# A change to a kernel

A Trainium2 kernel in Tile. Each change is traced through the code before it is run; then its result is given, and at the end why.

## The inputs

From the reference program:

~~~python
D_MODEL = 1024
BATCH = 1
SEQ = 1024
DEPTH = 2
DEC_BATCH = 1
DEC_SEQ = 64
PAST_LEN = 1024
CHUNK = 64
N_EVEN = (DEPTH + 1) // 2
N_ODD = DEPTH // 2
D_POOL = D_MODEL // 2
POOL_WINDOWS = (2, 4, 8, 16)
N_POOL_GROUPS = len(POOL_WINDOWS)
POOL_GROUP = D_POOL // N_POOL_GROUPS
POOL_STATE = max(POOL_WINDOWS) - 1
D_RNN = D_MODEL // 2
N_RNN_BLOCKS = 8
RNN_BLOCK = D_RNN // N_RNN_BLOCKS
CONV_WIDTH = 4
RG_C = 8.0
HEAD_DIM = 64
N_Q_HEADS = D_MODEL // HEAD_DIM
N_KV_HEADS = 4
GROUP = N_Q_HEADS // N_KV_HEADS
WINDOW = 128
N_MEM = 256
N_MEM_HEADS = 4
MEM_HEAD_DIM = D_MODEL // N_MEM_HEADS
D_FF = 4 * D_MODEL
EPS = 1e-6
NEG_INF = -1e30
kernel_name = 'hybrid_stream_pool_rglru_swa_step'
~~~

The reference program's inputs, by name, type and shape:

~~~text
x_prompt: float32 [1, 1024, 1024]
x_sample: float32 [1, 64, 1024]
state_pool: float32 [1, 1, 15, 512]
state_conv: float32 [1, 1, 3, 512]
state_lru: float32 [1, 1, 512]
cache_swa_k: float32 [1, 1, 128, 4, 64]
cache_swa_v: float32 [1, 1, 128, 4, 64]
cache_mem_k: float32 [2, 1, 256, 4, 256]
cache_mem_v: float32 [2, 1, 256, 4, 256]
mem_prompt: float32 [1, 256, 1024]
norm_mix: float32 [2, 1024]
norm_cross: float32 [2, 1024]
norm_mem: float32 [2, 1024]
norm_mlp: float32 [2, 1024]
norm_final: float32 [1024]
w_in_even: float32 [1, 1024, 1536]
conv_w: float32 [1, 4, 512]
conv_b: float32 [1, 512]
w_rg_a: float32 [1, 8, 64, 64]
b_rg_a: float32 [1, 512]
w_rg_x: float32 [1, 8, 64, 64]
b_rg_x: float32 [1, 512]
rg_lambda: float32 [1, 512]
pool_w: float32 [1, 4, 128, 128]
pool_scale: float32 [1, 512]
w_out_even: float32 [1, 1024, 1024]
w_qkv_odd: float32 [1, 1024, 1536]
attn_sinks: float32 [1, 16]
w_o_odd: float32 [1, 1024, 1024]
w_mq: float32 [2, 1024, 1024]
w_mk: float32 [2, 1024, 1024]
w_mv: float32 [2, 1024, 1024]
w_mo: float32 [2, 1024, 1024]
w_up: float32 [2, 1024, 4096]
w_down: float32 [2, 4096, 1024]
~~~

## The kernel

This version passes the check below. Parts that the changes do not touch are left out, as marked.

~~~python
from contextlib import ExitStack
import concourse.bass as bass
import concourse.tile as tile
from concourse import mybir
from concourse.masks import make_identity
F32 = mybir.dt.float32
F32R = mybir.dt.float32r
AF = mybir.ActivationFunctionType
OP = mybir.AluOpType
AX = mybir.AxisListType
D = 1024
KC = D // 128
NT1 = 512
NT2 = 576
T = NT1 + NT2
WIDTH = (NT1, NT2)
START = (0, NT1)
BLOCKS = (((0, 512),), ((0, 288), (288, 288)))
NFF = 32
EPS = 1e-6
NCOL = 9
G_MIX, G_CROSS, G_MEM, G_MLP, G_FIN = 0, 2, 4, 6, 8
V_CONVW, V_CONVB, V_BA, V_BX, V_LAM, V_PSC, V_SCONV, V_SLRU, V_SPOOL = 0, 4, 5, 6, 7, 8, 9, 12, 13
NV = 28
RW = (512, 580)
HALVES = [range(4), range(4, 8)]
U11, U21, U22, T1, T2, T3, T4, U12 = range(8)
S1, S2, S3, S4 = range(4)
SEVEN = [
# ... lines 30 to 37 left out
TH = T // 2
def body(ctx, tc, I, O):
    nc = tc.nc
    act, dve, pool, pe = nc.scalar, nc.vector, nc.gpsimd, nc.tensor
    PSUM = bass.MemoryType.PSUM
    def dram(t, offset, ap):
        return bass.AP(tensor=t.tensor, offset=t.offset + offset, ap=ap)
    def f32(ap):
        return ap.bitcast(F32)
    const = ctx.enter_context(tc.tile_pool(name="const", bufs=1))
    xpool = ctx.enter_context(tc.tile_pool(name="xp", bufs=1))
    wst = ctx.enter_context(tc.tile_pool(name="wst", bufs=3))
    wpp = ctx.enter_context(tc.tile_pool(name="wpp", bufs=3))
    hpp = ctx.enter_context(tc.tile_pool(name="hpp", bufs=8))
    nrm = ctx.enter_context(tc.tile_pool(name="nrm", bufs=1))
    scr = ctx.enter_context(tc.tile_pool(name="scr", bufs=1, space=bass.MemoryType.DRAM))
    ps_mm = ctx.enter_context(tc.tile_pool(name="ps_mm", bufs=2, space=PSUM))
    ps_s = ctx.enter_context(tc.tile_pool(name="ps_s", bufs=4, space=PSUM))
    ps_t = ctx.enter_context(tc.tile_pool(name="ps_t", bufs=2, space=PSUM))
    def bank(p, tag):
        return p.tile([128, 512], F32, tag=tag, name=tag)
    def mm_bank():
        return bank(ps_mm, "mm")
    def s_bank():
        return bank(ps_s, "s")
    def t_bank():
        return bank(ps_t, "t")
    def cols(w, c0, n, k0=0, nk=KC):
        ncols = w.shape[-1]
        return [(slice(0, 128), None, dram(w, k0 * 128 * ncols + c0, [[ncols, 128], [128 * ncols, nk], [1, n]]))]
    def q_cols(w, p, g):
        ncols = w.shape[-1]
        return [(slice(0, 128), h, dram(w, (8 * p + 4 * h + g) * 64, [[ncols, 128], [128 * ncols, KC], [1, 64]]))
                for h in range(2)]
    def o_rows(w, n):
        ncols = w.shape[-1]
        out = []
        for h in range(2):
            for p in range(2):
                src = dram(w, (8 * p + 4 * h) * 64 * ncols + n * 128, [[ncols, 64], [64 * ncols, 4], [1, 128]])
                out.append((slice(64 * h, 64 * h + 64), p, src))
        return out
# ... lines 80 to 86 left out
    def plan_dense(w, order, tag):
        for n in order:
            plan.append(((tag, n), "n", cols(w, n * 128, 128)))
    IN_ORDER = [4, 8, 0, 5, 9, 1, 6, 10, 2, 7, 3, 11]
    def plan_cross(l):
        for s in range(2):
            plan_dense(I["w_mq"][l], range(8), ("mq", l, s))
            plan_dense(I["w_mo"][l], range(8), ("mo", l, s))
# ... lines 95 to 99 left out
                def quarter(c, r):
                    return dram(w, (4 * g + r) * 128 * D + c * 512, [[D, 128], [256 * D, 2], [1, 512]])
# ... lines 102 to 117 left out
    sums = [[scr.tile([128, 2, 2, 512], F32, name=f"sums{l}_{g}") for g in range(8)] for l in range(2)]
# ... lines 119 to 133 left out
    class Weights:
        def __init__(self):
            self.loaded, self.split, self.used = 0, 0, 0
            self.stage, self.tiles = {}, {}
            self.staged, self.more = 0, None
            self.stop, self.room = stops[0], 3
            self.turn = 0
        def load(self):
            if self.loaded >= self.stop or self.staged >= self.room:
                return False
            key, kind, pieces = plan[self.loaded][:3]
            self.staged += 1
            st = wst.tile([128, 1024], F32, tag="st", name="st")
            for rows, part, src in pieces:
                if kind == "n":
                    dst = st.rearrange("p (k n) -> p k n", n=128)
                elif kind == "d":
                    dst = st.rearrange("p (k n) -> p k n", n=256)
                elif kind == "s":
                    dst = st.rearrange("p (k n) -> p k n", n=512)
                elif kind == "q":
                    dst = st.rearrange("p (k h n) -> p k h n", h=2, n=64)[:, :, part]
                else:
                    dst = st.rearrange("p (q k n) -> p q k n", q=2, n=128)[rows, part]
                nc.sync.dma_start(dst, src)
            if kind == "s":
                self.combine(st, *plan[self.loaded][3:])
            self.stage[self.loaded] = st
            self.loaded += 1
            return True
        def combine(self, st, more, keep):
            for op, src in more:
# ... lines 166 to 168 left out
                for i in range(2):
                    if tag == "sx":
                        t = self.more.tile([128, 512], F32, tag=f"sx{i}", name=f"sx{i}", bufs=1)
                    else:
                        t = nrm.tile([128, NT2], F32, tag=tag if tag == "rb" else ("ss", "sq")[i], name="sx",
# ... lines 174 to 185 left out
        def do_split(self):
            st = self.stage.pop(self.split)
            key, kind = plan[self.split][:2]
            if kind == "s" and key[3] < 5:
                wt = self.more.tile([128, 2, 1024], F32R, tag="wd", name="wd", bufs=5)
            else:
                wt = wpp.tile([128, 2, 1024], F32R, tag="wp", name="wp")
            act.activation(wt[:, 0], st, AF.Copy)
            dve.tensor_tensor(wt[:, 1], st, f32(wt[:, 0]), OP.subtract)
            self.tiles[self.split] = wt
            self.staged -= 1
            self.split += 1
        def ahead(self, n=2):
            while self.split < min(self.used + n, self.stop):
                while self.load():
                    pass
                if plan[self.split][1] == "s" and self.more is None:
                    return
                self.do_split()
            while self.load():
                pass
        def resume(self, l, room):
            self.stop, self.room = (stops + [len(plan)])[l + 1], room
        def get(self, key):
            assert plan[self.used][0] == key, (plan[self.used][0], key)
            if self.used not in self.tiles:
                self.ahead()
            wt = self.tiles.pop(self.used)
            self.used += 1
            n = {"d": 256, "s": 512}.get(plan[self.used - 1][1], 128)
            return wt.rearrange("p a (k n) -> p a k n", n=n)
    W = Weights()
    def product(ps, small, big, in_order=False):
        terms = small + big
        for i, (a, b) in enumerate(terms):
            m = pe.matmul(ps, a, b, start=i == 0, stop=i == len(terms) - 1)
            if in_order:
                tc.keep_in_program_order(m)
    def dense(ps, wt, c0, nk, rhs, order=None):
        terms = []
        for ks in order or [range(nk)]:
            small, big = [], []
            for k in ks:
                h, l = rhs(k)
                wh, wl = wt[:, 0, k, c0:c0 + 128], wt[:, 1, k, c0:c0 + 128]
                small += [(wl, h), (wh, l)]
                big.append((wh, h))
            terms += small + big
        product(ps, terms, [])
    def split(h, l, src, on_act=True):
        if on_act:
            act.activation(h, src, AF.Copy)
        else:
            dve.tensor_copy(h, src)
        dve.tensor_tensor(l, src, f32(h), OP.subtract)
    class Pair:
        def __init__(self, whole=True):
            self.h, self.l = [], []
            if whole:
                self.more()
                self.more()
        def more(self):
            self.h.append(hpp.tile([128, 4, NT2], F32R, tag="hp", name="hpH"))
            self.l.append(hpp.tile([128, 4, NT2], F32R, tag="hp", name="hpL"))
        def at(self, c, c0=0, n=None, rows=slice(0, 128)):
            n = NT2 - c0 if n is None else n
            return (self.h[c // 4][rows, c % 4, c0:c0 + n], self.l[c // 4][rows, c % 4, c0:c0 + n])
        def rhs(self, c0, n):
            return lambda k: self.at(k, c0, n)
    ident = const.tile([128, 128], F32, name="ident")
    make_identity(nc, ident)
    ones = const.tile([128, 1], F32, name="ones")
    dve.memset(ones, 1.0)
    mhalf = const.tile([128, 8], F32, name="mhalf")
    dve.memset(mhalf, -0.5)
    gcol = const.tile([128, KC, NCOL], F32, name="gcol")
    vcol = const.tile([128, 4, NV], F32, name="vcol")
    sink = const.tile([128, 2, 8], F32, name="sink")
    nsink = const.tile([128, 2, 8], F32, name="nsink")
    x = [[xpool.tile([128, WIDTH[s]], F32, name=f"x{s}_{c}") for c in range(KC)] for s in range(2)]
    class Norm:
        def __init__(self, s, g, pair=True, plain=False):
            self.s, self.g, self.plain = s, g, plain
            self.n = WIDTH[s]
            self.rc = self.rb = None
            self.count = 0
            self.pair = Pair() if pair and not plain else None
            self.out = None if pair else [hpp.tile([128, 4, NT2], F32, tag="hp", name="yT") for _ in range(2)]
            if pair or plain:
                self.ss = nrm.tile([128, NT2], F32, tag="ss", name="ss", bufs=1)
            else:
                self.ss = hpp.tile([128, 4, NT2], F32, tag="hp", name="ssT")[:, 0]
        def chunk(self, c):
            xc, n = x[self.s][c], self.n
            g = gcol[:, c, self.g:self.g + 1]
            if self.plain:
                pass
            elif self.pair is not None:
                h, l = self.pair.at(c, 0, n)
                act.activation(h, xc, AF.Copy, scale=g)
                dve.scalar_tensor_tensor(l, xc, g, f32(h), OP.mult, OP.subtract)
            else:
                act.activation(self.out[c // 4][:, c % 4, :n], xc, AF.Copy, scale=g)
            self.count += 1
            if self.count == 1:
                act.activation(self.ss[:, :n], xc, AF.Square)
            else:
                sq = nrm.tile([128, NT2], F32, tag="sq", name="sq", bufs=1)
                act.activation(sq[:, :n], xc, AF.Square)
                dve.tensor_tensor(self.ss[:, :n], self.ss[:, :n], sq[:, :n], OP.add)
        def columns(self, bank=t_bank):
            if self.rc is not None:
                return
            n = self.n
            nb = (n + 127) // 128
            ps = bank()
            for b in range(nb):
                m = min(128, n - 128 * b)
                pe.matmul(ps[:m, b:b + 1], self.ss[:, 128 * b:128 * b + m], ones, start=True, stop=True)
            self.rc = nrm.tile([128, 8], F32, tag="rc", name="rc", bufs=2)
            rc = self.rc
            for m, b0, b1 in ((128, 0, 4), (64, 4, nb)):
                if b1 > b0:
                    dve.tensor_scalar(rc[:m, b0:b1], ps[:m, b0:b1], 1.0 / D, EPS, op0=OP.mult, op1=OP.add)
                    pool.tensor_tensor(rc[:m, b0:b1], rc[:m, b0:b1], mhalf[:m, b0:b1], OP.pow)
        def rows(self, bank=t_bank):
            if self.rb is not None:
                return
            self.columns(bank)
            n = self.n
            self.rb = nrm.tile([128, NT2], F32, tag="rb", name="rb", bufs=2)
            ps = bank()
            for b in range(4):
                pe.transpose(ps[:, 128 * b:128 * b + 128], self.rc[:, b:b + 1].to_broadcast([128, 128]), ident)
            act.activation(self.rb[:, :512], ps, AF.Copy)
            if n > 512:
                ps = bank()
                pe.transpose(ps[:, :64], self.rc[:64, 4:5].to_broadcast([64, 128]), ident[:64, :64])
                act.activation(self.rb[:, 512:n], ps[:, :64], AF.Copy)
    def load_vectors(p):
        v1 = p.tile([NCOL, D], F32, name="v1")
        for i, nm in ((G_MEM, "norm_mem"), (G_MIX, "norm_mix"), (G_CROSS, "norm_cross"), (G_MLP, "norm_mlp")):
            pool.dma_start(v1[i:i + 2], I[nm])
        pool.dma_start(v1[G_FIN:G_FIN + 1], I["norm_final"][None, :])
        v2 = p.tile([NV, 512], F32, name="v2")
# ... lines 331 to 334 left out
        raw = p.tile([128, 16], F32, name="sinks")
# ... lines 336 to 341 left out
        ps = t_bank()
        for c in range(KC):
            pe.transpose(ps[:, c * NCOL:(c + 1) * NCOL], v1[:, c * 128:(c + 1) * 128], ident[:NCOL, :NCOL])
        dve.tensor_copy(gcol.rearrange("p a b -> p (a b)"), ps[:, :KC * NCOL])
        ps = t_bank()
        for c in range(4):
            pe.transpose(ps[:, c * NV:(c + 1) * NV], v2[:, c * 128:(c + 1) * 128], ident[:NV, :NV])
        dve.tensor_copy(vcol.rearrange("p a b -> p (a b)"), ps[:, :4 * NV])
    def load_x(s):
# ... lines 351 to 353 left out
        for b in range(4):
            if b % 2 == 0:
                t = hpp.tile([128, 4, NT2], F32, tag="hp", name="xn").rearrange("p a b -> p (a b)")
            nat.append(t[:, b % 2 * D:b % 2 * D + D])
            pool.dma_start(nat[b], xp[START[s] + 128 * b:START[s] + 128 * b + 128, :])
        if s:
            t = hpp.tile([128, 4, NT2], F32, tag="hp", name="xn").rearrange("p a b -> p (a b)")
            nat.append(t[:, :D])
            pool.dma_start(nat[4][:64], xs)
        yield
        for c in range(KC):
            ps = t_bank()
            for b in range(4):
                pe.transpose(ps[:, 128 * b:128 * b + 128], nat[b][:, c * 128:(c + 1) * 128], ident)
            act.activation(x[s][c][:, :512], ps, AF.Copy)
            if s:
                ps = s_bank()
                pe.transpose(ps[:, :64], nat[4][:64, c * 128:(c + 1) * 128], ident[:64, :64])
                dve.tensor_copy(x[s][c][:, 512:], ps[:, :64])
            yield
    kvd = {}
    def memory_load(p):
        mn = p.tile([128, 2, D], F32, name="memn")
        gm = p.tile([2, D], F32, name="memg")
        nc.sync.dma_start(gm, I["norm_mem"])
        nc.sync.dma_start(mn[:, 0], I["mem_prompt"][0, :128])
        W.load()
        nc.sync.dma_start(mn[:, 1], I["mem_prompt"][0, 128:])
        W.load()
        ps = t_bank()
        for c in range(KC):
            pe.transpose(ps[:, 2 * c:2 * c + 2], gm[:, c * 128:(c + 1) * 128], ident[:2, :2])
        gT = p.tile([128, KC, 2], F32, name="memgT")
        dve.tensor_copy(gT.rearrange("p a b -> p (a b)"), ps[:, :2 * KC])
        banks = [t_bank(), t_bank(), s_bank(), s_bank()]
        for b in range(2):
            for c in range(KC):
                at = 256 * (c % 2) + 128 * b
                pe.transpose(banks[c // 2][:, at:at + 128], mn[:, b, c * 128:(c + 1) * 128], ident)
        return mn, banks, gT
    def factors(p, mn):
        ms = p.tile([128, 2], F32, name="mems")
        junk = hpp.tile([128, 4, NT2], F32, tag="hp", name="junk").rearrange("p a b -> p (a b)")[:, :D]
        for b in range(2):
            act.activation(junk, mn[:, b], AF.Square, accum_out=ms[:, b:b + 1])
        dve.tensor_scalar(ms, ms, 1.0 / D, EPS, op0=OP.mult, op1=OP.add)
        pool.tensor_tensor(ms, ms, mhalf[:, :2], OP.pow)
        rb = p.tile([128, 256], F32, name="memrb")
        ps = mm_bank()
        for b in range(2):
            pe.transpose(ps[:, 128 * b:128 * b + 128], ms[:, b:b + 1].to_broadcast([128, 128]), ident)
        act.activation(rb, ps[:, :256], AF.Copy)
        return ms, rb
    def memory_kv(p, mn, banks, gT):
        mT = p.tile([128, KC, 256], F32, name="memT")
        for l in range(2):
            mh = p.tile([128, KC, 256], F32R, tag="mh", name="mh", bufs=1)
            ml = p.tile([128, KC, 256], F32R, tag="ml", name="ml", bufs=1)
            for c in range(KC):
                g = gT[:, c, l:l + 1]
                src = mT[:, c] if l else banks[c // 2][:, 256 * (c % 2):256 * (c % 2) + 256]
                act.activation(mh[:, c], src, AF.Copy, scale=g)
                dve.scalar_tensor_tensor(ml[:, c], src, g, f32(mh[:, c]), OP.mult, OP.subtract)
                if l == 0 and c % 2:
                    dve.tensor_copy(mT[:, c - 1:c + 1].rearrange("p a b -> p (a b)"), banks[c // 2])
            if l == 0:
                ms, rb = factors(p, mn)
            for j in range(4):
                kT = p.tile([128, 2, 256], F32, tag="kT", name="kT", bufs=2)
                nat = p.tile([128, 2, 256], F32, tag="mnat", name="mnat", bufs=3)
                for c in range(2):
                    wt = W.get(("mk", l, 2 * j + c))
                    ps = mm_bank()
                    dense(ps[:, :256], wt, 0, KC, lambda k: (mh[:, k], ml[:, k]))
                    dve.tensor_tensor(kT[:, c], ps[:, :256], rb, OP.mult)
                    W.ahead()
                pt = t_bank()
                for m in range(2):
                    for c in range(2):
                        pe.transpose(pt[:, (2 * m + c) * 128:(2 * m + c + 1) * 128], kT[:, c, m * 128:(m + 1) * 128],
                                     ident)
                act.activation(nat.rearrange("p a b -> p (a b)"), pt, AF.Copy)
                pool.dma_start(O["mem_k_p"][l, 0, :, j, :].rearrange("(m p) d -> p m d", p=128), nat)
                kvd[l, 0, j] = scr.tile([128, 2, 256], F32, name=f"kT{l}_{j}")
                pool.dma_start(kvd[l, 0, j], kT)
                nat = p.tile([128, 2, 256], F32, tag="mnat", name="mnat", bufs=3)
                pv = [s_bank(), s_bank()]
                for i in range(2):
                    wt = W.get(("mv", l, j, i))
                    for b in range(2):
                        for k in range(4):
                            h, lo = (t[:, 4 * i + k, b * 128:b * 128 + 128] for t in (mh, ml))
                            terms = ((lo, wt[:, 0, k]), (h, wt[:, 1, k]), (h, wt[:, 0, k]))
                            for t, (x_, w_) in enumerate(terms):
                                pe.matmul(pv[b][:, :256], x_, w_, start=i + k + t == 0, stop=i + k + t == 6)
                    W.ahead()
                for b in range(2):
                    act.activation(nat[:, b], pv[b][:, :256], AF.Copy, scale=ms[:, b:b + 1])
                pool.dma_start(O["mem_v_p"][l, 0, :, j, :].rearrange("(m p) d -> p m d", p=128), nat)
                kvd[l, 1, j] = scr.tile([128, 2, 256], F32, name=f"v{l}_{j}")
                pool.dma_start(kvd[l, 1, j], nat)
                yield
    class Mixer:
        def __init__(self, p, queue):
            self.p, self.queue, self.owner = p, queue, {}
            self.y, self.jobs, self.open = [None, None], [[], []], [True, False]
            pwH = p.tile([128, 4, 128], F32R, name="pwH")
            pwL = p.tile([128, 4, 128], F32R, name="pwL")
            st = hpp.tile([128, 4, NT2], F32, tag="hp", name="gst")[:, :, :128]
# ... lines 463 to 466 left out
            for gi, nm in enumerate(("w_rg_a", "w_rg_x")):
                gH = p.tile([128, 4, 128], F32R, name=f"gwH{gi}")
                gL = p.tile([128, 4, 128], F32R, name=f"gwL{gi}")
                st = hpp.tile([128, 4, NT2], F32, tag="hp", name="gst")[:, :, :128]
# ... lines 471 to 476 left out
            self.inv = p.tile([128, 16], F32, name="inv")
            pool.iota(self.inv, pattern=[[1, 16]], base=1, channel_multiplier=0, allow_small_or_imprecise_dtypes=True)
            self.invc = p.tile([128, 4, 16], F32, name="invc")
# ... lines 480 to 483 left out
            self.tail_x = p.tile([128, 4, 3], F32, name="tail_x")
            self.tail_p = p.tile([128, 4, 15], F32, name="tail_p")
            self.tail_h = p.tile([128, 4], F32, name="tail_h")
            self.state = p.tile([128, 2, 4, 19], F32, name="state")
        def decay(self):
            p = self.p
            lam = vcol[:, :, V_LAM]
            t = p.tile([128, 8, 4], F32, name="dec")
# ... lines 492 to 494 left out
            dve.tensor_scalar(pos, pos, 0.0, None, op0=OP.max)
            act.activation(e, ab, AF.Exp, scale=-1.0)
            dve.tensor_scalar(z, e, 2.0, None, op0=OP.add)
            dve.reciprocal(z, z)
# ... lines 499 to 506 left out
            self.c8 = p.tile([128, 2, 4], F32, name="c8")
            dve.tensor_scalar(self.c8[:, 0], s, -8.0, None, op0=OP.mult)
            dve.tensor_scalar(self.c8[:, 1], s, 8.0, None, op0=OP.mult)
        def pieces(self, s):
            return ((0, 512, 0),) if s == 0 else ((0, 512, 0), (512, 64, 1))
        def scaled(self, dst, pad, s, b, ps, rb):
            b0, bn = b
            for o, n, q in self.pieces(s):
                lo, hi = max(o, b0), min(o + n, b0 + bn)
                if lo < hi:
                    at = lo + pad * (q + 1)
                    dve.tensor_tensor(dst[:, at:at + hi - lo], ps[:, lo - b0:hi - b0], rb[:, lo:hi], OP.mult)
        def tile_of(self, tag, width, job):
            old = self.owner.setdefault(tag, [])
            while len(old) >= 2 and not old[-2].done:
                self.queue.step()
            old.append(job)
            return self.p.tile([128, width], F32, tag=tag, name=tag, bufs=2)
        def project(self, s, norm):
            rb = None
            for idx, n in enumerate(IN_ORDER):
# ... lines 528 to 558 left out
        def out_pair(self, s):
            if self.y[s] is None:
                self.y[s] = Pair()
            return self.y[s]
        def gap(self, s, t, pad):
            return [(t[:, o + pad * q:o + pad * q + n], o, n) for o, n, q in self.pieces(s)]
        def rnn_chunk(self, s, c, U, job):
# ... lines 566 to 576 left out
            xc = p.tile([128, 580], F32, tag="xc", name="xc", bufs=1)
# ... lines 578 to 584 left out
            xh = p.tile([128, 580], F32R, tag="xh", name="xh", bufs=1)
            xl = p.tile([128, 580], F32R, tag="xl", name="xl", bufs=1)
# ... lines 587 to 590 left out
            for gi, nm in enumerate("ri"):
                g = p.tile([128, 580], F32, tag="gate" + nm, name="gate" + nm, bufs=1)
# ... lines 593 to 600 left out
            a = p.tile([128, 580], F32, tag="a", name="a", bufs=1)
            t = p.tile([128, 580], F32, tag="t", name="t", bufs=1)
# ... lines 603 to 611 left out
            h = p.tile([128, 580], F32, tag="h", name="h", bufs=1)
# ... lines 613 to 624 left out
            G = job.gate
# ... lines 626 to 635 left out
        def pool_chunk(self, s, g, U):
            p = self.p
            if s == 0:
                L = 527
                dve.memset(U[:, 0:15], 0.0)
                dve.tensor_copy(self.tail_p[:, g], U[:, 512:527])
            else:
                L = 606
# ... lines 644 to 648 left out
            for k in range(g + 1):
                nxt = p.tile([128, 606], F32, tag=f"A{k % 2}", name=f"A{k % 2}", bufs=1)
# ... lines 651 to 656 left out
            d = p.tile([128, NT2], F32, tag="d", name="d", bufs=1)
# ... lines 658 to 666 left out
            dh = p.tile([128, 580], F32R, tag="xh", name="dh", bufs=1)
            dl = p.tile([128, 580], F32R, tag="xl", name="dl", bufs=1)
# ... lines 669 to 683 left out
        def states(self):
            p = self.p
            for q, suffix in ((0, "p"), (1, "s")):
                ps = t_bank()
                for c in range(4):
                    pe.transpose(ps[:19, c * 128:(c + 1) * 128], self.state[:, q, c], ident)
                o = p.tile([19, 512], F32, tag="so", name="so", bufs=1)
                act.activation(o, ps[:19], AF.Copy)
                pool.dma_start(O["pool_" + suffix][0, 0], o[0:15])
                pool.dma_start(O["conv_" + suffix][0, 0], o[15:18])
                pool.dma_start(O["lru_" + suffix][0], o[18:19])
# ... lines 695 to 697 left out
        def __init__(self):
            self.jobs = []
        def add(self, job):
            self.jobs.append(job)
        def step(self, n=1):
            for _ in range(n):
                for job in list(self.jobs):
                    said = next(job.gen, "end")
                    if said == "end":
                        job.done = True
                        self.jobs.remove(job)
                    if said is None:
                        break
        def drain(self):
            while self.jobs:
                self.step()
# ... lines 714 to 726 left out
    def cross(l, s, norm, p, then):
# ... lines 728 to 730 left out
        def load_kv(j, which, q):
            if j < 4 and q <= s:
                tag = "kv"[which] + str(q)
                t = p.tile([128, 2, 2, 256], F32R, tag=tag, name=tag, bufs=2 - q)
                st = p.tile([128, 2, 256], F32, tag="kvst", name="kvst", bufs=2)
# ... lines 736 to 750 left out
        def query(j):
            qh = p.tile([128, 2, NT2], F32R, tag="qh", name="qh", bufs=1)
            ql = p.tile([128, 2, NT2], F32R, tag="ql", name="ql", bufs=1)
            for c in range(2):
# ... lines 755 to 763 left out
                for b0, bn, ps in pss:
                    q32 = p.tile([128, 512], F32, tag="q32", name="q32", bufs=1)
# ... lines 766 to 774 left out
        def scores(j):
            qh, ql = st["q", j]
            ps_of = []
            for q, bl in groups:
# ... lines 779 to 789 left out
                mx = p.tile([128, 2], F32, tag="mx", name="mx", bufs=3)
                sm = p.tile([128, 2], F32, tag="sm", name="sm", bufs=3)
                pr = p.tile([128, 2, 256], F32, tag="pr", name="pr", bufs=3)
# ... lines 793 to 800 left out
        def flip(j):
            prs = st.pop(("p", j))
            t = p.tile([128, 2, 2, NT2], F32R, tag="tp", name="tp", bufs=1)
# ... lines 804 to 814 left out
        def values(j):
# ... lines 816 to 831 left out
            if s:
# ... lines 833 to 843 left out
                o32 = p.tile([128, 2, 2, 64], F32, tag="o32", name="o32", bufs=1)
# ... lines 845 to 868 left out
    def fetch_u(us, p, m, g):
        ur = p.tile([128, 2, TH], F32, tag="ur", name="ur", bufs=3)
        nc.sync.dma_start(ur, us[g][:, SEVEN[m][1]])
        return ur
    def load_u(us, p, m, g, ur=None):
        ur = fetch_u(us, p, m, g) if ur is None else ur
        t = hpp.tile([128, 4, NT2], F32R, tag="hp", name="uhl").rearrange("p a b -> p (a b)")
        h, lo = (t[:, 2 * TH * i:2 * TH * i + 2 * TH] for i in range(2))
        split(h, lo, ur.rearrange("p a b -> p (a b)"))
        return t[:, :4 * TH].rearrange("p (i k t) -> p i k t", i=2, k=2)
    def gains(s, g, raw, c):
        h = WIDTH[s] // 2
        for t in range(2):
            act.activation(raw[f"B{c // 4 + 1}{t + 1}"][:, c % 4], x[s][c][:, t * h:t * h + h], AF.Copy,
                           scale=gcol[:, c, g:g + 1])
    def operands(s, g, nm, raw, ops, alloc):
        h = WIDTH[s] // 2
        def scaled(dst, k0, t):
            if alloc is not None:
                factor = nm.rb[:, t * h:t * h + h].unsqueeze(1).to_broadcast([128, 4, h])
                dve.tensor_tensor(dst, dst, factor, OP.mult)
                return
            for c in range(4):
                dve.scalar_tensor_tensor(dst[:, c], x[s][k0 + c][:, t * h:t * h + h], gcol[:, k0 + c, g:g + 1],
                                         nm.rb[:, t * h:t * h + h], OP.mult, OP.mult)
        def parts(b):
            if b not in ops:
                ops[b] = alloc(b)
            split(ops[b][:, 0], ops[b][:, 1], raw[b])
# ... lines 898 to 925 left out
    WT = dict(zip((1, 2, 3, 4, 5, 6, 7), ("A11", "A12", "S4", "A22", "S1", "S2", "S3")))
    BT = dict(zip((1, 2, 3, 4, 5, 6, 7), ("B11", "B21", "B22", "T4", "T1", "T2", "T3")))
    STREAM = ["A22", "A11", "S2", "S1", "A12", "S3", "S4"]
    class Up:
# ... lines 930 to 953 left out
        def load(self, k, odd):
            if k < len(self.streams):
                st = wst.tile([128, 1024], F32, tag="st", name="st")
                w, n = I["w_up"][self.l], 2 * self.streams[k] + odd
                nc.sync.dma_start(st.rearrange("p (k n) -> p k n", n=128), cols(w, n * 128, 128)[0][2])
                self.st[k, odd] = st
        def weights(self, w):
# ... lines 961 to 966 left out
            if len(self.wp) == j:
                if j % 2 == 0:
                    self.pair = wpp.tile([128, 2, 1024], F32R, tag="wp", name="wp") if j < 6 else self.one
# ... lines 970 to 988 left out
        def first(self, n):
            if n == 5:
                self.load(0, 1)
                self.load(0, 0)
                self.load(1, 1)
            if n >= 5:
                for i in [i for i in sorted(self.at) if i <= 0]:
                    while self.at[i] and (self.at[i][0] // 2 <= n - 5 or n == 7):
                        self.weights(self.at[i].pop(0))
        def run(self, ops, bufs, us, hook):
            banks, cs, done = {}, {}, set()
            def add(to, a, b, op=OP.add):
                dve.tensor_tensor(to, b, a, op)
# ... lines 1002 to 1010 left out
            def finish(r):
# ... lines 1012 to 1014 left out
                if not sums_of_u:
                    sums_of_u.extend(nrm.tile([128, NT2], F32, tag=tag, name=tag, bufs=1) for tag in ("ss", "sq"))
# ... lines 1017 to 1056 left out
    def mlp(l, back, nm, last):
        g = G_MLP + l
        up = Up(l)
        us = [scr.tile([128, 7, 2, TH], F32, name=f"u{l}_{i}") for i in range(8)]
        def wide(name, dtype=F32):
            return hpp.tile([128, 4, NT2], dtype, tag="hp", name=name).rearrange("p a b -> p (a b)")
        def raws(s):
            h = WIDTH[s] // 2
            pairs = [t[:, :8 * h].rearrange("p (i c t) -> p i c t", i=2, c=4) for t in map(wide, ("rc", "ra", "rb"))]
            raw = {b: pairs[i // 2][:, i % 2] for i, b in enumerate(("T1", "T2", "B11", "B12", "B22", "B21"))}
            raw["T4"] = raw["B11"]
            return raw
        def operand(b):
            return wide(b, F32R).rearrange("p (i k t) -> p i k t", i=2, k=4)
        with phase(f"mlp{l}") as outer:
            up.one = outer.tile([128, 2, 512], F32R, name="wp7")
            one = outer.tile([128, 1152], F32, name="uC2")
            held = ExitStack()
            p = held.enter_context(phase(f"up{l}"))
            ops = [{b: p.tile([128, 2, 4, 256], F32R, name=f"{b}_{l}") for b in BT.values()}, {}]
# ... lines 1077 to 1080 left out
            def then(n):
                for _ in range(3):
                    next(make, None)
                if n == 5:
                    assert next(make, None) is None
                    raw1.update(raws(1))
                    for c in range(5):
                        gains(1, g, raw1, c)
                if n >= 5:
                    gains(1, g, raw1, n)
                up.first(n)
# ... lines 1092 to 1173 left out
    class Window:
        def __init__(self, p):
            self.p = p
            self.k = [[p.tile([128, 128 + NT2], F32R, name=f"k{i}_{a}") for i in range(2)] for a in range(2)]
            self.vz = [p.tile([128, 2, 2, 192], F32R, name=f"vz{b}") for b in range(7)]
            for t in self.vz:
                dve.memset(f32(t[:, :, :, 64:128]), 0.0)
            self.bd = [p.tile([128, 2, 128], F32R, name=f"bd{b}") for b in range(3)]
            for t in self.bd:
                dve.memset(f32(t), 0.0)
            self.ck = [p.tile([128, 2, 128], F32R, name=f"ck{a}") for a in range(2)]
        def block(self, b):
            return self.vz[b % 5 if b < 8 else 5 + b // 10]
        def put(self, b, src, rows=slice(0, 128), which=slice(0, 2)):
            at = slice(0, 3, 2) if which == slice(0, 2) else slice(2 * which.start, 2 * which.start + 1)
            h, l = (self.block(b)[rows, part].rearrange("p i (a d) -> p i a d", d=64)[:, :, at] for part in range(2))
            split(h, l, src[rows, :, which])
        def caches(self):
# ... lines 1192 to 1195 left out
            kn = p.tile([128, 256], F32, tag="nat", name="nat", bufs=1)
            pool.dma_start(kn, ck.rearrange("m k d -> m (k d)"))
            vm = cv.rearrange("m k d -> m (k d)")
            vn = p.tile([128, 256], F32, tag="nat", name="nat", bufs=1)
# ... lines 1200 to 1202 left out
            vn = p.tile([128, 256], F32, tag="nat", name="nat", bufs=1)
# ... lines 1204 to 1212 left out
        def project(self, s, norm):
# ... lines 1214 to 1222 left out
            for i in range(4):
# ... lines 1224 to 1233 left out
                wide = p.tile([128, 64 + NT2], F32, tag="r", name="kv32", bufs=2)
# ... lines 1235 to 1272 left out
            for pg in range(8):
                wt = W.get((("q", s), pg))
                for b0, bn in (((0, 512),), ((0, 320), (320, 256)))[s]:
                    ps = mm_bank()
                    dense(ps[:, :bn], wt, 0, KC, norm.pair.rhs(b0, bn))
                    q32 = p.tile([128, 512], F32, tag="q32", name="q32", bufs=1)
# ... lines 1279 to 1287 left out
        def store(self, ps, nm):
            p = self.p
            nat = p.tile([128, 256], F32, tag="nat", name="nat", bufs=1)
            act.activation(nat, ps[:, :256], AF.Copy)
            pool.dma_start(O[nm + "_p"][0, 0].rearrange("m k d -> m (k d)"), nat)
            nat = p.tile([128, 256], F32, tag="nat", name="nat", bufs=1)
            act.activation(nat[:64], ps[:64, 256:512], AF.Copy)
            pool.dma_start(O[nm + "_s"][0, 0, 64:128].rearrange("m k d -> m (k d)"), nat[:64])
        def queries(self, tiles, i):
            return tiles[i].rearrange("p a b -> p (a b)").rearrange("p (n g t) -> p n g t", g=4, t=64)
        def turns(self, n):
            return (0, 1) if n % 2 == 0 else (1, 0)
        def valid(self, n):
            return ((128, 192), (0, 64)) if n == 0 else ((64, 192), (64, 192)) if n == 1 else ((0, 192), (0, 192))
        def value_blocks(self, n):
            if n == 16:
                return 9, 10, 10, 9
            if n == 0:
                return None, None, 0, 0
            return n // 2 - 1 + n % 2, n // 2, n // 2 + n % 2, n // 2 - 1 if n > 1 else None
# ... lines 1308 to 1322 left out
        def maxima(self, j):
            n, i, p = j["n"], j["i"], self.p
            mx, es = (p.tile([128, 4], F32, tag=nm, name=nm, bufs=3) for nm in ("mx", "es"))
            cs = slice(4 * i, 4 * i + 4)
            for f, (lo, hi) in enumerate(self.valid(n)):
                dve.tensor_reduce(mx[:, 2 * f:2 * f + 2], j["s"][f][:, :, lo:hi], axis=AX.X, op=OP.max, negate=True)
            dve.tensor_tensor(mx, mx, nsink[:, n % 2, cs], OP.min)
            dve.tensor_tensor(es, mx, sink[:, n % 2, cs], OP.add)
            j["mx"], j["es"] = mx, es
        def exponentials(self, j):
            n, p = j["n"], self.p
            pr = p.tile([128, 2, 384], F32, tag="pr", name="pr", bufs=2)
            sm = p.tile([128, 4], F32, tag="sm", name="sm", bufs=3)
            for f, (lo, hi) in enumerate(self.valid(n)):
                if n == 1:
                    act.activation(pr[:, :, 192 * f:192 * f + 64], j["s"][f][:, :, lo:lo + 64], AF.Copy, scale=0.0)
                for gp in range(2):
                    c = 2 * f + gp
# ... lines 1341 to 1344 left out
        def factors(self, j):
            if "factors" in j:
                return
            j["factors"] = True
            dve.tensor_tensor(j["sm"], j["sm"], j["es"], OP.add)
            dve.reciprocal(j["sm"], j["sm"])
        def normalise(self, j):
            if "normal" in j:
                return
            j["normal"] = True
            for f, (lo, hi) in enumerate(self.valid(j["n"])):
                part = j["pr"][:, :, 192 * f + lo:192 * f + hi]
                by = j["sm"][:, 2 * f:2 * f + 2].unsqueeze(2).to_broadcast([128, 2, hi - lo])
                pool.tensor_tensor(part, part, by, OP.mult)
        def flip(self, j):
            n, pr = j["n"], j["pr"]
            if n:
                j["big"] = t_bank()
                for f in range(2):
                    for gp in range(2):
                        c0 = 256 * f + 128 * gp
                        pe.transpose(j["big"][:, c0:c0 + 128], pr[:, gp, 256 * f:256 * f + 128], ident)
            j["small"] = mm_bank()
            for gp in range(2):
                pe.transpose(j["small"][:, 128 * gp:128 * gp + 128], pr[:, gp, 128:256], ident)
        def spread(self, j):
            n, i = j["n"], j["i"]
            t = hpp.tile([128, 4, NT2], F32R, tag="hp", name="probs").rearrange("p a b -> p (a b)")
            th, tl = t[:, :768], t[:, 768:1536]
            j["th"], j["tl"] = th, tl
            act.activation(th[:, 512:768], j["small"][:, :256], AF.Copy)
            if n:
                act.activation(th[:, :512], j["big"], AF.Copy)
            blocks = self.value_blocks(n)
            for f, a in enumerate(self.turns(n)):
                if blocks[2 + f] is not None:
                    rows = slice(64 * f, 64 * f + 64)
                    src = self.block(blocks[2 + f])[rows, :, i, 128 * a:128 * a + 64]
                    dst = self.bd[2 if n == 16 else n % 2][rows, :, 64 * a:64 * a + 64]
                    if f:
                        dve.tensor_copy(dst, src)
                    else:
                        act.activation(dst, src, AF.Copy)
        def rest(self, j):
            dve.tensor_tensor(j["tl"][:, 512:768], j["small"][:, :256], f32(j["th"][:, 512:768]), OP.subtract)
            if j["n"]:
                dve.tensor_tensor(j["tl"][:, :512], j["big"], f32(j["th"][:, :512]), OP.subtract)
        def values(self, j):
# ... lines 1393 to 1395 left out
            def add(vh, vl, ts):
                few.extend([(vl, th[:, ts]), (vh, tl[:, ts])])
                most.append((vh, th[:, ts]))
            bd = self.bd[2 if n == 16 else n % 2]
            add(bd[:, 0], bd[:, 1], slice(512, 768))
            for f, a in enumerate(self.turns(n)):
                if n:
                    v, cs = self.block(blocks[f]), slice(64 * a, 64 * a + 128)
                    add(v[:, 0, i, cs], v[:, 1, i, cs], slice(256 * f, 256 * f + 256))
            j["o"] = mm_bank()
            product(j["o"][:, :256], few, most)
        def result(self, j, part):
            n, i = j["n"], j["i"]
            c0 = 64 * (n - 8 * (n >= 8))
            if len(self.o.h) <= i:
                self.o.more()
            h, l = (t[i][:, :, c0:c0 + 64] for t in (self.o.h, self.o.l))
            src = j["o"][:, :256].rearrange("p (g t) -> p g t", g=4)
            if part == 0:
                act.activation(h, src, AF.Copy)
            else:
                dve.tensor_tensor(l, src, f32(h), OP.subtract)
        def start(self, s):
            chunks = [4, 5, 6, 7, 0, 1, 2, 3] if s == 0 else list(range(8, 17))
            self.jobs = [dict(n=n, i=i) for i in range(2) for n in chunks]
            self.o = Pair(False)
        def step(self, t):
            def at(k):
                return [self.jobs[t - k]] if 0 <= t - k < len(self.jobs) else []
# ... lines 1425 to 1446 left out
        def attend(self):
            with tc.manual_schedule():
                for t in range(2, len(self.jobs) + 3):
                    self.step(t)
    def prepared(s, g, plain=False):
        norm = Norm(s, g, plain=plain)
        for c in range(KC):
            norm.chunk(c)
        norm.rows()
        return norm
    def phase(name):
        return tc.tile_pool(name=name, bufs=1, reuse_waits="tile")
    def store_y(norm, bank):
        s = norm.s
        norm.columns(bank)
        nb = 4 + s
        ys = []
        for b in range(nb):
            if b % 2 == 0:
                t = hpp.tile([128, 4, NT2], F32, tag="hp", name="ysb").rearrange("p a b -> p (a b)")
            ys.append(t[:, b % 2 * D:b % 2 * D + D])
        for h in range(2):
            for b in range(nb):
                m = 128 if b < 4 else 64
                y = ys[b]
                pt = s_bank()
                for c in range(4):
                    pe.transpose(pt[:m, c * 128:(c + 1) * 128], norm.out[h][:, c, b * 128:b * 128 + m], ident)
                if (b + h) % 2 == 0:
                    act.activation(y[:m, 512 * h:512 * h + 512], pt[:m], AF.Copy, scale=norm.rc[:m, b:b + 1])
                else:
                    dve.tensor_scalar(y[:m, 512 * h:512 * h + 512], pt[:m], norm.rc[:m, b:b + 1], None, op0=OP.mult)
                dst = O["y_sample"][0] if b == 4 else O["y_prompt"][0, START[s] + 128 * b:START[s] + 128 * b + 128]
                nc.sync.dma_start(dst[:, 512 * h:512 * h + 512], y[:m, 512 * h:512 * h + 512])
    def main():
        with phase("memory") as p:
            mem = memory_load(p)
# ... lines 1484 to 1491 left out
            assert not todo
        norm = prepared(0, G_MIX)
        with phase("mixer") as p:
            q = Queue()
            mx = Mixer(p, q)
            first = mx.project(0, norm)
            for _ in IN_ORDER[1:]:
                next(first)
                q.step(5)
            next(first)
            norm = prepared(1, G_MIX)
            q.step(5)
            second = mx.project(1, norm)
            for _ in range(3):
                next(second)
# ... lines 1507 to 1517 left out
        for l in range(2):
            if l == 1:
                with phase("window") as p:
                    win = Window(p)
                    win.caches()
                    win.project(0, norms[0])
                    win.attend()
                    norm = prepared(1, G_MIX + 1)
                    project_back(0, ("wo", 0), win.o, order=HALVES, spare=4)
                    win.project(1, norm)
                    win.attend()
                    c1 = prepared(0, G_CROSS + 1)
                    project_back(1, ("wo", 1), win.o, order=HALVES, spare=2)
            with phase(f"cross{l}") as p:
# ... lines 1532 to 1534 left out
                back = cross(l, 1, nexts[0], p, lambda: nexts.append(prepared(0, G_MLP + l, True)))
            norms = [None, None]
            def last(s):
                if s > l:
                    while True:
                        yield
                norms[s] = Norm(s, G_FIN, pair=False) if l else Norm(s, G_MIX + 1)
                for c in range(4, 8):
                    norms[s].chunk(c)
                for c in range(4):
                    yield
                    norms[s].chunk(c)
                if l:
                    store_y(norms[s], s_bank)
                else:
                    norms[s].rows(s_bank)
            mlp(l, back, nexts[1], last)
    main()
_INS = ['x_prompt', 'x_sample', 'state_pool', 'state_conv', 'state_lru', 'cache_swa_k', 'cache_swa_v', 'cache_mem_k',
        'cache_mem_v', 'mem_prompt', 'norm_mix', 'norm_cross', 'norm_mem', 'norm_mlp', 'norm_final', 'w_in_even',
        'conv_w', 'conv_b', 'w_rg_a', 'b_rg_a', 'w_rg_x', 'b_rg_x', 'rg_lambda', 'pool_w', 'pool_scale', 'w_out_even',
        'w_qkv_odd', 'attn_sinks', 'w_o_odd', 'w_mq', 'w_mk', 'w_mv', 'w_mo', 'w_up', 'w_down']
_OUTS = [('y_prompt', (1, 1024, 1024)), ('y_sample', (1, 64, 1024)), ('pool_p', (1, 1, 15, 512)),
# ... lines 1558 to 1561 left out
def kernel(**inputs):
# ... lines 1563 to 1567 left out
    for name in _INS:
        a = _np.ascontiguousarray(inputs[name])
        arrays[f"in_{name}_dram"] = a
        ins[name] = nc.dram_tensor(f"in_{name}_dram", a.shape, mybir.dt.from_np(a.dtype), kind="ExternalInput").ap()
    for name, shape in _OUTS:
        outs[name] = nc.dram_tensor(f"out_{name}_dram", shape, F32, kind="ExternalOutput").ap()
# ... lines 1574 to 1578 left out
~~~

## The check

Each version is built for the chip and then run in the instruction-level simulator with its race detector on. The run must end, and the outputs must be finite and agree with the reference within bounds. A version can fail by a data race, a semaphore race, a deadlock, NaN or inf, wrong values, a read of memory that it has not written, or a refusal by the build. The simulator fills memory that was never written with NaN and refuses most reads of bytes that still belong to an earlier tile. Tile gives a tile its slot at its first write; tiles of one tag take their slots in the order in which the code first writes them, while other ready work may be reordered; a deadlock over slots is found when the kernel is built.

## Change 1, to the kernel above

~~~diff
--- before.py
+++ after.py
@@ -375,16 +375,16 @@
     def memory_load(p):
         mn = p.tile([128, 2, D], F32, name="memn")
         gm = p.tile([2, D], F32, name="memg")
-        nc.sync.dma_start(gm, I["norm_mem"])
+        act.dma_start(gm, I["norm_mem"])
         nc.sync.dma_start(mn[:, 0], I["mem_prompt"][0, :128])
+        nc.sync.dma_start(mn[:, 1], I["mem_prompt"][0, 128:])
         W.load()
-        nc.sync.dma_start(mn[:, 1], I["mem_prompt"][0, 128:])
         W.load()
         ps = t_bank()
         for c in range(KC):
             pe.transpose(ps[:, 2 * c:2 * c + 2], gm[:, c * 128:(c + 1) * 128], ident[:2, :2])
         gT = p.tile([128, KC, 2], F32, name="memgT")
-        dve.tensor_copy(gT.rearrange("p a b -> p (a b)"), ps[:, :2 * KC])
+        act.activation(gT.rearrange("p a b -> p (a b)"), ps[:, :2 * KC], AF.Copy)
         banks = [t_bank(), t_bank(), s_bank(), s_bank()]
         for b in range(2):
             for c in range(KC):
@@ -1458,26 +1458,34 @@
         return tc.tile_pool(name=name, bufs=1, reuse_waits="tile")
     def store_y(norm, bank):
         s = norm.s
-        norm.columns(bank)
         nb = 4 + s
         ys = []
         for b in range(nb):
             if b % 2 == 0:
                 t = hpp.tile([128, 4, NT2], F32, tag="hp", name="ysb").rearrange("p a b -> p (a b)")
             ys.append(t[:, b % 2 * D:b % 2 * D + D])
-        for h in range(2):
-            for b in range(nb):
-                m = 128 if b < 4 else 64
-                y = ys[b]
-                pt = s_bank()
-                for c in range(4):
-                    pe.transpose(pt[:m, c * 128:(c + 1) * 128], norm.out[h][:, c, b * 128:b * 128 + m], ident)
-                if (b + h) % 2 == 0:
-                    act.activation(y[:m, 512 * h:512 * h + 512], pt[:m], AF.Copy, scale=norm.rc[:m, b:b + 1])
-                else:
-                    dve.tensor_scalar(y[:m, 512 * h:512 * h + 512], pt[:m], norm.rc[:m, b:b + 1], None, op0=OP.mult)
-                dst = O["y_sample"][0] if b == 4 else O["y_prompt"][0, START[s] + 128 * b:START[s] + 128 * b + 128]
-                nc.sync.dma_start(dst[:, 512 * h:512 * h + 512], y[:m, 512 * h:512 * h + 512])
+        def rows(h, b):
+            return 128 if b < 4 else 64
+        def turn(h, b):
+            m = rows(h, b)
+            pt = s_bank()
+            for c in range(4):
+                pe.transpose(pt[:m, c * 128:(c + 1) * 128], norm.out[h][:, c, b * 128:b * 128 + m], ident)
+            return pt
+        def out(h, b, pt):
+            m, y = rows(h, b), ys[b]
+            if (b + h) % 2 == 0:
+                act.activation(y[:m, 512 * h:512 * h + 512], pt[:m], AF.Copy, scale=norm.rc[:m, b:b + 1])
+            else:
+                dve.tensor_scalar(y[:m, 512 * h:512 * h + 512], pt[:m], norm.rc[:m, b:b + 1], None, op0=OP.mult)
+            dst = O["y_sample"][0] if b == 4 else O["y_prompt"][0, START[s] + 128 * b:START[s] + 128 * b + 128]
+            nc.sync.dma_start(dst[:, 512 * h:512 * h + 512], y[:m, 512 * h:512 * h + 512])
+        ahead = [(1, b, turn(1, b)) for b in range(3 + s)]
+        norm.columns(bank)
+        for h, b, pt in ahead:
+            out(h, b, pt)
+        for h, b in [(1, b) for b in range(3 + s, nb)] + [(0, b) for b in range(nb)]:
+            out(h, b, turn(h, b))
     def main():
         with phase("memory") as p:
             mem = memory_load(p)
@@ -1545,7 +1553,7 @@
                     yield
                     norms[s].chunk(c)
                 if l:
-                    store_y(norms[s], s_bank)
+                    store_y(norms[s], mm_bank if s else s_bank)
                 else:
                     norms[s].rows(s_bank)
             mlp(l, back, nexts[1], last)
~~~

### Trace

1. The diff, hunk by hunk.
- `memory_load`: the load of `gm` ([2, 1024] F32) moves from the sync queue to the ACT queue.
- `memory_load`: the DMA into `mn[:, 1]` now precedes both `W.load()` calls instead of standing between them.
- `memory_load`: the copy of 16 PSUM columns into `gT` moves from VectorE `tensor_copy` to ScalarE `activation(..., AF.Copy)`.
- `store_y`: `norm.columns(bank)` moves behind the first 3+s groups of transposes. Half h=1 goes out before h=0. Up to 3+s `pt` tiles of tag "s" (4 slots) are held together. The tags touched are "s", "mm", "rc" and "hp".
- `last`: for s=1 the bank of `columns` becomes `mm_bank` (tag "mm", 2 slots); for s=0 it stays `s_bank`.

2. `act.dma_start(gm, I["norm_mem"])`. Is a DMA from this queue legal? The Trainium skill, on its DMA page, says plain DMAs from SP or ACT both use the hardware descriptor path. This one neither casts nor accumulates. Source and destination are both [2, 1024] F32.
The first reader is `pe.transpose(ps[:, 2 * c:2 * c + 2], gm[:, c * 128:(c + 1) * 128], ident[:2, :2])`. It reads the same tile `gm`, so Tile derives the dependency and places the wait whichever queue issued the DMA. There is no manual schedule in this function.

3. The DMA into `mn[:, 1]` writes bytes 4096..8191 of each partition of `mn`, and `mn[:, 0]` writes bytes 0..4095, so they do not overlap. The `W.load()` calls write `wst` tiles of tag "st". `self.staged >= self.room` still sees the same two calls in the same relative order, so the plan index and the "st" slots are unchanged. The transposes of `mn[:, b, ...]` come later in code and depend on the `mn` DMAs through the tile. Moving the DMA reorders issue only.

4. `act.activation(gT.rearrange("p a b -> p (a b)"), ps[:, :2 * KC], AF.Copy)`. `gT` is [128, 8, 2], 16 elements, and the input is `ps[:, :16]`. The eight transposes write columns 0..15: c=0 writes 0..1, c=3 writes 6..7, c=7 writes 14..15, all 128 partitions each. No unwritten column is read.
ScalarE may read PSUM and write SBUF, both F32. `gT` is later an ACT `scale=g` and a VectorE scalar. Could ACT read it stale from its own preceding write? That is a RAW on a Tile tile, which Tile tracks and orders with semaphores. The t bank is released after this read just as after the old one, and the next `t_bank()` pair in `banks` has two slots: the first takes the free slot, the second waits on this copy. The copy waits only on the gm transposes, so the chain ends.

5. `store_y`, coverage. For s=0, nb=4. `ahead` holds (1,0), (1,1), (1,2); the remainder is (1,3), then (0,0)..(0,3): eight pieces, each once. For s=1, nb=5. `ahead` holds (1,0)..(1,3); the remainder is (1,4), then (0,0)..(0,4): ten pieces, each once. In `rows`, b=4 gives 64, so the last slice is columns 512..576 of `norm.out[h]`, equal to WIDTH[1]. For s=0 the last slice is 384..512, equal to WIDTH[0].
The inner name `rows` hides nothing that `norm.columns` uses.

6. New read order. `turn(1, b)` reads `norm.out[1][:, c, ...]`. In `last`, `chunk(4..7)` writes `out[1]` and the later chunks write `out[0]`, all before `store_y` is called. Both halves have writers before any transpose.
`out` reads `norm.rc[:m, b:b + 1]`. Is `rc` still None at any use? `ahead` calls only `turn`, which does not touch `rc`; then `norm.columns(bank)` sets it; then the first `out`. For s=1, the loop `((128, 0, 4), (64, 4, nb))` writes `rc[:64, 4:5]`, and b=4 reads 64 rows. Every element read has been written.

7. The "hp" slots. The `ys` tiles get slots at first write. The old order of first writes was b=0, 2, 4; the new one is (1,0), (1,2), then (1,4) for s=1. These match the order of the `tile()` calls. Both old and new code read the ss tile in `columns` before any `ys` write. The live set of store_y itself is two `yT`, one `ssT` and 2 or 3 `ysb`, at most 6 of 8. `ys[b]` for b=1 and b=3 is the second half of the tile: 1024+1024=2048 elements of 4*576=2304, inside it.

8. The "s" slots, s=0. Three pt tiles take three slots with no reader yet issued. `columns(s_bank)` needs the fourth: matmuls at columns 0..3, then a VectorE read, and it frees. Then `out(1,0)` frees the first pt. The next `turn(1,3)` needs one slot, and at least one is free. Within `store_y` the peak is exactly 4 and no tile waits on a later one.
For s=1, four pt tiles fill the tag. `columns` with `s_bank` would then want a fifth while every release needs `rc`, a cycle; but the diff passes `mm_bank if s else s_bank`. The mm tile needs no "s" slot, so the cycle is absent. After that, `out(1,0)` frees a slot for `turn(1,4)`.

9. Could an enclosing caller hold an "s" bank across the call? `store_y` contains no yield, so only tiles first written before it and read after it matter. The old code needed one slot free; the new one needs all four at the peak. `mlp` and the down pass that steps `last` are left out, so their banks cannot be counted. The printed lines show only that `last` prefers `s_bank` for `rows` and `store_y` over the default `t_bank`. For s=1 both an mm slot and four s slots are needed. By then `chunk` has run over all eight x chunks of s=1, so the products feeding them precede it in code. No printed line shows a held bank.

10. PSUM rules for the moved `columns`. An mm tile is [128, 512] F32, one bank, so outputs `ps[:m, b:b + 1]` with b up to 4 fit. Each matmul has `start=True`. Does a later start clear an earlier column? The Trainium skill, on its PSUM page, says it clears written bits, not data, and nothing accumulates afterwards; VectorE reads `ps[:128, 0:4]` and `ps[:64, 4:5]`, both written. Bank collisions are kept off by Tile's per-bank tracking, and live tiles have separate banks.

11. `out` on engines. (1,0): (0+1)%2=1 goes to VectorE; (1,1) goes to ScalarE; (0,0) to ScalarE. The two halves of one `ys` row block are disjoint columns 0..511 and 512..1023. The output DMA takes the same slice just written and lands on distinct DRAM columns. Values are unchanged, since each piece has the same arithmetic.

12. Weighing. The riskiest new access is the group of held pt banks in `store_y`. Within the printed lines it closes by `range(3 + s)` against 4 "s" slots, with `mm_bank if s else s_bank` keeping `columns` out of the full tag. The remaining doubt is an "s" or "mm" bank held by the unseen down pass, which would show as a slot deadlock at build. No printed line leads there, so the forecast is a pass.

Verdict before the run: it passes the check (chance of passing: 80 in 100).

### Result

The version passed the check.

## Why change 1 passed

A near version deadlocked:

~~~text
DeadlockException: Deadlock detected!
Tile s_28588 (needed by I-28589, InstMatmult from kernel.py::304) is waiting for a slot of tag 's' (without tag= or offset=, a tile's tag is its name) of pool 'ps_s' (bufs=4); all of that tag's slots are held by s_28568, s_28573, s_28578, s_28583.
Tile sq_28642 (needed by I-28643, InstActivation from kernel.py::294) is waiting for a slot of tag 'sq' (without tag= or offset=, a tile's tag is its name) of pool 'nrm' (bufs=1); all of that tag's slots are held by sq_28638.
If the tiles on a line above must be live at the same time, raise bufs= for their tag or give some of them another tag.
[cut]
~~~

From that version to this one:

~~~diff
--- before.py
+++ after.py
@@ -1481,9 +1481,9 @@
             dst = O["y_sample"][0] if b == 4 else O["y_prompt"][0, START[s] + 128 * b:START[s] + 128 * b + 128]
             nc.sync.dma_start(dst[:, 512 * h:512 * h + 512], y[:m, 512 * h:512 * h + 512])
-        ahead = [(1, b, turn(1, b)) for b in range(4)]
+        ahead = [(1, b, turn(1, b)) for b in range(3 + s)]
         norm.columns(bank)
         for h, b, pt in ahead:
             out(h, b, pt)
-        for h, b in [(1, b) for b in range(4, nb)] + [(0, b) for b in range(nb)]:
+        for h, b in [(1, b) for b in range(3 + s, nb)] + [(0, b) for b in range(nb)]:
             out(h, b, turn(h, b))
     def main():
~~~

The place where it could most easily break is `store_y` for s=0, where `columns` gets `s_bank`. The transposes in `ahead` hold "s" tiles that only `out` releases, and `out` reads `norm.rc`, which `norm.columns(bank)` writes afterwards.

`range(3 + s)` gives three held tiles for s=0, and `columns` takes the last of the four slots of `ps_s`. For s=1 it gives four, but `last` passes `mm_bank if s else s_bank`, so `columns` draws on "mm" instead.

The near version differs only in `range(4)` and its remainder. For s=0 all four slots are then full before `columns` asks. The message fits: `s_28588`, needed by I-28589, an `InstMatmult`, waits on tag 's', whose slots are held by `s_28568`, `s_28573`, `s_28578` and `s_28583`. The matmul is likely the first one in `columns` and the four holders are likely the `pt` tiles. The line about `sq_28642` is likely a knock-on, since the `sq` lines are untouched.

The deciding rule comes from the code and the message: a tile whose slots are all held waits, and these holders can be freed only through the waiter. That version was never a program, so nothing of it reached a chip.

The trace in hindsight. The forecast was right. Step 8 decided it: three `pt` tiles plus the bank of `columns` make four "s" slots for s=0, while s=1 puts `columns` on "mm". It described the cycle of a fifth request while every release needs `rc`, which is the near version's deadlock, met there for s=0.

Step 9 rested on the left-out parts of `mlp` and the down pass. The build settles its doubt: no "s" or "mm" bank held there closes a slot cycle with `store_y`. The run also settles the read order of step 6 and the outputs of steps 5 and 11 within the check's bounds. It settles nothing about the chip.

To carry over. When transposes are moved ahead of the step that computes the factor their evacuation needs, count the held PSUM tiles plus any bank that step takes from the same tag against `bufs`, separately for each value of s.
